# Moving the evacuation of the latent h2 transposes from the vector engine to the scalar engine, and regrouping the first context top-k passes around the first expert step

A Trainium2 kernel in raw Bass, reviewed for correctness before it was run.

## The reference

~~~python
import jax, jax.numpy as jnp
from jax import lax
import numpy as np
D_MODEL = 1024
BATCH = 1
SEQ = 128
DEPTH = 1
DEC_BATCH = 1
DEC_SEQ = 512
PAST_LEN = 128
GRID_W = 64
EPS = 1e-6
FOURIER_GROUPS = 8
FOURIER_GROUP_DIM = 128
FOURIER_DIM = FOURIER_GROUPS * FOURIER_GROUP_DIM
D_INNER = 2 * D_MODEL
HEAD_DIM = 64
N_HEADS = D_INNER // HEAD_DIM
N_GROUPS = 4
HEADS_PER_GROUP = N_HEADS // N_GROUPS
D_STATE = 128
GN = N_GROUPS * D_STATE
CONV_DIM = D_INNER + 2 * GN
CONV_W = 5
CHUNK = 128
COL_Z = FOURIER_DIM
COL_XBC = COL_Z + D_INNER
COL_DT = COL_XBC + CONV_DIM
COL_GATE = COL_DT + 2 * N_HEADS
D_IN_PROJ = COL_GATE + 2 * D_MODEL
PEER_HEADS = 8
N_KEYS = 128
N_EXPERTS = N_KEYS * N_KEYS
D_KEY = 256
HALF_KEY = D_KEY // 2
TOPK = 16
TOKEN_BLOCK = 128
kernel_name = 'hybrid_fnet_ssd_peer_diffusion_step'
def _rmsnorm(x, w):
    xf = x.astype(jnp.float32)
    y = xf * lax.rsqrt(jnp.mean(xf * xf, axis=-1, keepdims=True) + EPS)
    return (y * w.astype(jnp.float32)).astype(x.dtype)
def _grid_posemb(rows, dtype):
    r = jnp.repeat(jnp.arange(rows, dtype=jnp.float32), GRID_W)
    col = jnp.tile(jnp.arange(GRID_W, dtype=jnp.float32), rows)
    quarter = D_MODEL // 4
    omega = 1.0 / (10000.0 ** (jnp.arange(quarter, dtype=jnp.float32) / quarter))
    ar = r[:, None] * omega
    ac = col[:, None] * omega
    return jnp.concatenate([jnp.sin(ar), jnp.cos(ar), jnp.sin(ac), jnp.cos(ac)], axis=-1).astype(dtype)
def _fourier_mix(u):
    b, L, _ = u.shape
    ug = u.astype(jnp.float32).reshape(b, L, FOURIER_GROUPS, FOURIER_GROUP_DIM)
    f = jnp.fft.fft2(ug, axes=(1, 3), norm='ortho').real
    return f.reshape(b, L, FOURIER_DIM).astype(u.dtype)
def _centred_dwconv(u, w, bias):
    pad = CONV_W // 2
    L = u.shape[1]
    up = jnp.pad(u, ((0, 0), (pad, pad), (0, 0)))
    out = bias
    for k in range(CONV_W):
        out = out + up[:, k:k + L] * w[k]
    return out
def _ssd_scan(x, dt_raw, Bm, Cm, a_log, dt_bias, d_skip, h0):
    f32 = jnp.float32
    b, L = x.shape[:2]
    nc = L // CHUNK
    dt = jax.nn.softplus(dt_raw.astype(f32) + dt_bias.astype(f32))
    dA = dt * (-jnp.exp(a_log.astype(f32)))
    xf = x.astype(f32)
    xc = (xf * dt[..., None]).reshape(b, nc, CHUNK, N_GROUPS, HEADS_PER_GROUP, HEAD_DIM)
    dAc = dA.reshape(b, nc, CHUNK, N_GROUPS, HEADS_PER_GROUP)
    Bc = Bm.astype(f32).reshape(b, nc, CHUNK, N_GROUPS, D_STATE)
    Cc = Cm.astype(f32).reshape(b, nc, CHUNK, N_GROUPS, D_STATE)
    cs = jnp.cumsum(dAc, axis=2)
    lower = jnp.tril(jnp.ones((CHUNK, CHUNK), dtype=bool))[:, :, None, None]
    seg = cs[:, :, :, None] - cs[:, :, None, :]
    decay_in = jnp.exp(jnp.where(lower, seg, -jnp.inf))
    cb = jnp.einsum('bclgn,bcsgn->bclsg', Cc, Bc)
    y_diag = jnp.einsum('bclsg,bclsgr,bcsgrp->bclgrp', cb, decay_in, xc)
    decay_to_end = jnp.exp(cs[:, :, -1:] - cs)
    chunk_states = jnp.einsum('bctgn,bctgr,bctgrp->bcgrpn', Bc, decay_to_end, xc)
    chunk_decay = jnp.exp(cs[:, :, -1])
    def carry_state(h, inp):
        st, dec = inp
        return h * dec[..., None, None] + st, h
    h_init = h0.astype(f32).reshape(b, N_GROUPS, HEADS_PER_GROUP, HEAD_DIM, D_STATE)
    h_last, h_enter = lax.scan(carry_state, h_init,
                               (jnp.moveaxis(chunk_states, 1, 0), jnp.moveaxis(chunk_decay, 1, 0)))
    h_enter = jnp.moveaxis(h_enter, 0, 1)
    y_off = jnp.einsum('bctgn,bcgrpn,bctgr->bctgrp', Cc, h_enter, jnp.exp(cs))
    y = (y_diag + y_off).reshape(b, L, N_HEADS, HEAD_DIM) + d_skip.astype(f32)[:, None] * xf
    return y, h_last.reshape(b, N_HEADS, HEAD_DIM, D_STATE)
def _ssd_branch(u_z, u_xbc, u_dt, w_conv, b_conv, a_log, dt_bias, d_skip, w_norm, h0):
    b, L = u_xbc.shape[:2]
    xbc = jax.nn.silu(_centred_dwconv(u_xbc, w_conv, b_conv))
    x = xbc[..., :D_INNER].reshape(b, L, N_HEADS, HEAD_DIM)
    Bm = xbc[..., D_INNER:D_INNER + GN].reshape(b, L, N_GROUPS, D_STATE)
    Cm = xbc[..., D_INNER + GN:].reshape(b, L, N_GROUPS, D_STATE)
    rev = lambda t: jnp.flip(t, axis=1)
    y_f, h_f = _ssd_scan(x, u_dt[..., :N_HEADS], Bm, Cm, a_log[0], dt_bias[0], d_skip[0], h0[:, 0])
    y_b, h_b = _ssd_scan(rev(x), rev(u_dt[..., N_HEADS:]), rev(Bm), rev(Cm),
                         a_log[1], dt_bias[1], d_skip[1], h0[:, 1])
    y = (y_f + rev(y_b)).reshape(b, L, D_INNER)
    y = _rmsnorm(y * jax.nn.silu(u_z.astype(jnp.float32)), w_norm).astype(u_z.dtype)
    return y, jnp.stack([h_f, h_b], axis=1)
def _token_mixer(h, h0, w_in, w_conv, b_conv, a_log, dt_bias, d_skip, ssd_norm, w_fourier, w_ssd_out, w_out):
    b, L, _ = h.shape
    proj = h @ w_in
    a_out = _fourier_mix(proj[..., :FOURIER_DIM]) @ w_fourier
    s_y, h_fin = _ssd_branch(proj[..., COL_Z:COL_XBC], proj[..., COL_XBC:COL_DT], proj[..., COL_DT:COL_GATE],
                             w_conv, b_conv, a_log, dt_bias, d_skip, ssd_norm, h0)
    b_out = s_y @ w_ssd_out
    gates = jax.nn.sigmoid(proj[..., COL_GATE:].astype(jnp.float32)).reshape(b, L, 2, D_MODEL)
    merged = (gates[:, :, 0] * a_out.astype(jnp.float32) + gates[:, :, 1] * b_out.astype(jnp.float32)).astype(h.dtype)
    return merged @ w_out, h_fin
def _peer(h, w_query, sub_keys, expert_u, expert_v):
    shape = h.shape
    blocks = h.reshape(-1, TOKEN_BLOCK, D_MODEL)
    def block_fn(xb):
        t = xb.shape[0]
        q = (xb @ w_query).reshape(t, PEER_HEADS, 2, HALF_KEY)
        s = jnp.einsum('thik,hink->thin', q, sub_keys).astype(jnp.float32)
        v_half, i_half = lax.top_k(s, TOPK)
        cand = (v_half[:, :, 0, :, None] + v_half[:, :, 1, None, :]).reshape(t, PEER_HEADS, TOPK * TOPK)
        cand_idx = (i_half[:, :, 0, :, None] * N_KEYS + i_half[:, :, 1, None, :]).reshape(t, PEER_HEADS, TOPK * TOPK)
        top_v, top_pos = lax.top_k(cand, TOPK)
        idx = jnp.take_along_axis(cand_idx, top_pos, axis=-1)
        g = jax.nn.softmax(top_v, axis=-1)
        u = expert_u[idx]
        act = jax.nn.gelu(jnp.einsum('thkd,td->thk', u, xb).astype(jnp.float32))
        v = expert_v[idx]
        return jnp.einsum('thk,thkd->td', (g * act).astype(xb.dtype), v)
    return lax.map(block_fn, blocks).reshape(shape)
def _layer(x, cond, h0, lw):
    (w_ada, b_ada, n_mix_pre, n_mix_post, n_ffn_pre, n_ffn_post, w_in, w_conv, b_conv, a_log, dt_bias,
     d_skip, ssd_norm, w_fourier, w_ssd_out, w_out, peer_query, peer_sub_keys, peer_u, peer_v) = lw
    m = jax.nn.silu(cond.astype(jnp.float32)) @ w_ada.astype(jnp.float32) + b_ada.astype(jnp.float32)
    m = m.astype(x.dtype)[:, None, :]
    shift1, scale1, gate1, shift2, scale2, gate2 = jnp.split(m, 6, axis=-1)
    h = _rmsnorm(x, n_mix_pre) * (1 + scale1) + shift1
    mix, h_fin = _token_mixer(h, h0, w_in, w_conv, b_conv, a_log, dt_bias, d_skip, ssd_norm,
                              w_fourier, w_ssd_out, w_out)
    x = x + gate1 * _rmsnorm(mix, n_mix_post)
    h = _rmsnorm(x, n_ffn_pre) * (1 + scale2) + shift2
    x = x + gate2 * _rmsnorm(_peer(h, peer_query, peer_sub_keys, peer_u, peer_v), n_ffn_post)
    return x, h_fin
def setup_inputs(seed: int = 0) -> dict:
    key = jax.random.key(seed)
    ks = jax.random.split(key, 32)
    f32 = jnp.float32
    nrm = lambda k, shape, s: jax.random.normal(k, shape, f32) * s
    dt0 = jnp.exp(jax.random.uniform(ks[14], (DEPTH, 2, N_HEADS), f32, np.log(1e-3), np.log(1e-1)))
    return {
        'x_prompt': nrm(ks[0], (BATCH, SEQ, D_MODEL), 1.0),
        'x_sample': nrm(ks[1], (DEC_BATCH, DEC_SEQ, D_MODEL), 1.0),
        'state_ssd': nrm(ks[2], (DEC_BATCH, DEPTH, 2, N_HEADS, HEAD_DIM, D_STATE), 0.1),
        'c': nrm(ks[3], (DEC_BATCH, D_MODEL), 1.0),
        'c_ctx': nrm(ks[4], (D_MODEL,), 1.0),
        'w_ada': nrm(ks[5], (DEPTH, D_MODEL, 6 * D_MODEL), 0.3 * D_MODEL ** -0.5),
        'b_ada': nrm(ks[6], (DEPTH, 6 * D_MODEL), 0.02),
        'norm_mix_pre': 1.0 + nrm(ks[7], (DEPTH, D_MODEL), 0.02),
        'norm_mix_post': 1.0 + nrm(ks[8], (DEPTH, D_MODEL), 0.02),
        'norm_ffn_pre': 1.0 + nrm(ks[9], (DEPTH, D_MODEL), 0.02),
        'norm_ffn_post': 1.0 + nrm(ks[10], (DEPTH, D_MODEL), 0.02),
        'w_in': nrm(ks[11], (DEPTH, D_MODEL, D_IN_PROJ), D_MODEL ** -0.5),
        'w_conv': nrm(ks[12], (DEPTH, CONV_W, CONV_DIM), CONV_W ** -0.5),
        'b_conv': nrm(ks[13], (DEPTH, CONV_DIM), 0.02),
        'a_log': jnp.log(jax.random.uniform(ks[15], (DEPTH, 2, N_HEADS), f32, 1.0, 16.0)),
        'dt_bias': dt0 + jnp.log(-jnp.expm1(-dt0)),
        'd_skip': 1.0 + nrm(ks[16], (DEPTH, 2, N_HEADS), 0.1),
        'ssd_norm': 1.0 + nrm(ks[17], (DEPTH, D_INNER), 0.02),
        'w_fourier': nrm(ks[18], (DEPTH, FOURIER_DIM, D_MODEL), FOURIER_DIM ** -0.5),
        'w_ssd_out': nrm(ks[19], (DEPTH, D_INNER, D_MODEL), D_INNER ** -0.5),
        'w_out': nrm(ks[20], (DEPTH, D_MODEL, D_MODEL), D_MODEL ** -0.5),
        'peer_query': nrm(ks[21], (DEPTH, D_MODEL, PEER_HEADS * D_KEY), D_MODEL ** -0.5),
        'peer_sub_keys': nrm(ks[22], (DEPTH, PEER_HEADS, 2, N_KEYS, HALF_KEY), HALF_KEY ** -0.5),
        'peer_u': nrm(ks[23], (DEPTH, N_EXPERTS, D_MODEL), D_MODEL ** -0.5),
        'peer_v': nrm(ks[24], (DEPTH, N_EXPERTS, D_MODEL), D_MODEL ** -0.5),
    }
def reference(x_prompt, x_sample, state_ssd, c, c_ctx, w_ada, b_ada, norm_mix_pre, norm_mix_post,
              norm_ffn_pre, norm_ffn_post, w_in, w_conv, b_conv, a_log, dt_bias, d_skip, ssd_norm,
              w_fourier, w_ssd_out, w_out, peer_query, peer_sub_keys, peer_u, peer_v):
    rows = x_sample.shape[1] // GRID_W
    ctx = x_prompt
    lat = x_sample + _grid_posemb(rows, x_sample.dtype)[None]
    zero_state = jnp.zeros((x_prompt.shape[0], 2, N_HEADS, HEAD_DIM, D_STATE), jnp.float32)
    ctx_states = []
    for l in range(DEPTH):
        lw = (w_ada[l], b_ada[l], norm_mix_pre[l], norm_mix_post[l], norm_ffn_pre[l], norm_ffn_post[l],
              w_in[l], w_conv[l], b_conv[l], a_log[l], dt_bias[l], d_skip[l], ssd_norm[l],
              w_fourier[l], w_ssd_out[l], w_out[l], peer_query[l], peer_sub_keys[l], peer_u[l], peer_v[l])
        ctx, h_ctx = _layer(ctx, c_ctx[None, :], zero_state, lw)
        ctx_states.append(h_ctx.astype(x_prompt.dtype))
        lat, _ = _layer(lat, c, state_ssd[:, l], lw)
    y_prompt = ctx
    y_sample = lat
    new_state_ssd = jnp.stack(ctx_states, axis=1)
    return (y_prompt, y_sample, new_state_ssd)
_drawn_inputs = setup_inputs
def setup_inputs(seed=0):
    import zlib
    import numpy as np
    out = dict(_drawn_inputs(seed))
    spreads = {}
    factors = {'state_ssd': 3.555,
     'norm_mix_post': 4.766,
     'norm_ffn_post': 8.0,
     'd_skip': 2.868,
     'ssd_norm': 4.597}
    for name, (base, spread) in spreads.items():
        noise = np.random.default_rng([zlib.crc32(name.encode()), seed]).standard_normal(out[name].shape)
        drawn = base * np.exp(spread * noise) if base else spread * noise
        out[name] = __import__('jax').numpy.asarray(drawn.astype(out[name].dtype))
    for name, factor in factors.items():
        out[name] = (out[name] * factor).astype(out[name].dtype)
    return out
~~~

## The kernel before

This version passed the check below.

Parts that the change does not touch are left out, as marked.

~~~python
from contextlib import ExitStack, contextmanager
import numpy as np
import concourse.bass as bass
from concourse import mybir
from concourse.bass import ds
F32 = mybir.dt.float32
BF16 = mybir.dt.bfloat16
U32 = mybir.dt.uint32
I32 = mybir.dt.int32
ACT = mybir.ActivationFunctionType
ALU = mybir.AluOpType
AX = mybir.AxisListType
P = 128
D = 1024
KT = D // P
NT = 5
LAT = (NT - 1) * P
TOK = NT * P
HEADS, HD, NG = 32, 64, 4
HG = HEADS // NG
GC = HG * HD
DI = HEADS * HD
TAPS = 5
COL_Z, COL_X = 1024, 3072
COL_B, COL_C = COL_X + DI, COL_X + DI + NG * P
COL_DT = COL_X + DI + 2 * NG * P
COL_GATE = COL_DT + 2 * HEADS
D_IN = COL_GATE + 2 * D
PH, TOPK, NKEY = 8, 16, 128
EPS = 1e-6
GELU_C, GELU_A = float(np.sqrt(2 / np.pi)), 0.044715
NEG = -1e30
LOWEST = -3.0e38
NSLOT = 8
NS = NT * PH
SH1, SC1, GA1, SH2, SC2, GA2 = range(6)
JOB_ADA, JOB_XBC, JOB_U, JOB_FO, JOB_GA, JOB_GB, JOB_SO, JOB_WO, JOB_Q = (
    0, 12, 20, 24, 26, 30, 32, 36, 38)
JOB_Z = (22, 23, 28, 29)
Q_U, Q_FO, Q_GA, Q_GB, Q_SO, Q_WO = 0, 20, 30, 50, 60, 80
Q_Z = (10, 15, 40, 45)
G_GA, G_Z = 10, (0, 5, 20, 25)
T_NORM1, T_XB, T_Y, T_MERGE, T_NORM2 = 0, 10, 38, 58, 68
XB_UNITS = 7
BESIDE = {2: 3, 5: 4, 8: 5}
THIRDS = (0, 3, 6, KT)
COPY_AT = {u + 1: i for u, i in BESIDE.items()}
CONV_AT = {2: 2, 4: 3, 7: 4}
SILU_AT = {1: 0, 2: 1, 3: 2, 5: 3, 8: 4}
FOURIER_BESIDE = {0: 3, 1: 4, 2: 5, 3: 6, 4: 7, 6: 8, 8: 9}
TURN = (4, 3, 2, 1, 0)
STATES = [(1, 4), (1, 3), (1, 2), (1, 0), (0, 0), (0, 1), (0, 2), (0, 3)]
# ... lines 53 to 76 left out
def layer_kernel(nc, a, outs):
    y_out, st_out = outs
    with ExitStack() as ctx:
        def sb(name, shape, dt=F32):
            return ctx.enter_context(nc.sbuf_tensor(name, shape, dt))
        def sem(name):
            return ctx.enter_context(nc.semaphore(name))
        bank = [ctx.enter_context(nc.psum_tensor(f"bank{i}", [P, 512], F32)) for i in range(8)]
# ... lines 85 to 105 left out
        KB = 256
# ... lines 107 to 113 left out
        Y = at(52, NT * DI).rearrange("p (t c) -> p t c", t=NT)
# ... lines 115 to 120 left out
        BT, CT = at(114.5, TOK), at(117, TOK)
# ... lines 122 to 126 left out
        H = at(165.75, 8 * 512).rearrange("p (d s c) -> p d s c", d=2, s=4)
# ... lines 128 to 132 left out
        FT = at(102, KT * TOK).rearrange("p (k t) -> p k t", k=KT)
# ... lines 134 to 174 left out
        S = {}
# ... lines 176 to 179 left out
        NAMES = ("consts_in x_in pos_in w_free tm_full tm_free tr_full tr_free cond_ready ada_rows ada_done coef_ready "
# ... lines 181 to 194 left out
        CONSTS = ["shp", "cond", "ada_b", "norms", "ssd_norm", "conv_w", "conv_b", "a_log", "dt_bias", "d_skip"]
# ... lines 196 to 200 left out
        def _(sp):
            for nm in ("cst_out", "out_done"):
                sp.nop().then_inc(s(nm), 16)
            for dst, name in ((shp, "shp"), (cond, "cond"), (adab, "ada_b"), (norms, "norms"), (ssdn, "ssd_norm"),
                              (convw, "conv_w"), (convb, "conv_b")):
                sp.dma_start(dst[:], a[name]).then_inc(s("consts_in"), 16)
            for i, name in enumerate(("a_log", "dt_bias", "d_skip")):
                sp.dma_start(hrow[:, i, :], a[name].partition_broadcast(P)).then_inc(s("consts_in"), 16)
            def load(n, src, cols, first=False, k=KT, off=0):
# ... lines 210 to 212 left out
                dst = dst.rearrange("p (k c) -> p k c", k=k)[:, :, off:off + cols]
                sp.dma_start(dst, src).then_inc(w_in[n % 2 if isinstance(n, int) else load.slot], 16)
            wada = a["w_ada"].rearrange("(k p) n -> p k n", p=P)
            load(0, wada[:, :, 0:512], 512, True)
# ... lines 217 to 230 left out
            def group_states(g, next_weights):
                next_weights()
                wait_alone(sp, s("y_full"), g * 10 + 1)
                wait_alone(sp, s("tr_free"), g * XB_UNITS + T_XB)
                sp.dma_start(H[:, 0, 0, :], a["state"][0, :, ds(g * GC, GC)]).then_inc(s("h0_in"), 16)
                sp.dma_start(H[:, 1, 3, :], a["state"][1, :, ds(g * GC, GC)]).then_inc(s("h0_in"), 16)
# ... lines 237 to 267 left out
            for j in range(2):
                load(JOB_WO + j, wo[:, :, 512 * j:512 * j + 512], 512)
            sp.wait_ge(s("tr_free"), T_NORM2)
            sp.dma_start(x1, a["x"].rearrange("(t p) c -> p t c", p=P)).then_inc(s("x1_in"), 16)
            sp.dma_start(pos1, a["pos"].rearrange("(t p) c -> p t c", p=P)).then_inc(s("x1_in"), 16)
# ... lines 273 to 293 left out
        def _(pe):
# ... lines 295 to 319 left out
            def transpose_unit(u, blocks, bk=None):
                if not isinstance(u, int) or u >= 2:
                    pe.wait_ge(s("tr_free"), u - 1)
                b = bank[5 + (u % 2 if bk is None else bk)]
                for i, blk in enumerate(blocks):
                    last = nc.tensor.transpose(b[:, i * P:(i + 1) * P], blk, ident)
                last.then_inc(s("tr_full"), 1)
            for t in range(NT):
                pe.wait_ge(s("xn_ready"), t + 1)
                for h in range(2):
                    transpose_unit(T_NORM1 + 2 * t + h,
                                   [x0[:, t, (4 * h + i) * P:(4 * h + i + 1) * P] for i in range(4)])
            pe.wait_ge(s("tr_free"), T_XB)
            pe.wait_ge(s("wdt_in"), 16)
            pe.wait_ge(s("coef_ready"), 1)
# ... lines 335 to 384 left out
            def scan_group(g, overlap):
# ... lines 386 to 400 left out
                last.then_inc(s("cb_full"), 1)
                pe.wait_ge(s("tr_free"), g * XB_UNITS + T_XB + 7)
                for k, (d, c) in enumerate(STATES):
                    if k == 3:
# ... lines 405 to 520 left out
            job(JOB_GB + 1, Q_GB + 5, hT)
            pe.wait_ge(s("tr_free"), T_MERGE)
            for v in range(8):
                kind, who = divmod(v, 2)
# ... lines 525 to 538 left out
            for t in range(NT):
                for h in range(2):
                    transpose_unit(T_MERGE + 2 * t + h,
                                   [a_out[:, t, (4 * h + i) * P:(4 * h + i + 1) * P] for i in range(4)])
            pe.wait_ge(s("tr_free"), T_NORM2)
            for j in range(2):
                job(JOB_WO + j, Q_WO + 5 * j, mT)
# ... lines 546 to 550 left out
            turn_h2(0)
            pe.wait_ge(s("tr_free"), T_NORM2 + 2)
            pe.wait_ge(s("tm_free"), Q_WO + 10)
            for j in range(4):
# ... lines 555 to 607 left out
            pe.wait_ge(s("sc_free"), 4)
            pe.wait_ge(s("tr_free"), T_NORM2 + 10)
            zero_sums(0)
            for piece in range(2 * KT):
# ... lines 612 to 622 left out
        def _(act):
            for nm in ("pv_done", "fs_out"):
                act.nop().then_inc(s(nm), 1)
            A = nc.scalar.activation
# ... lines 627 to 630 left out
            def take_ada(n):
                act.wait_ge(s("w_free"), n + 1)
                A(adar[0:2, 512 * n:512 * n + 512], bank[n % 2][0:2, :], ACT.Copy).then_inc(s("ada_rows"), 1)
            for n in range(4):
                take_ada(n)
            sq = hT.rearrange("p k t -> p (k t)")
            for t in range(NT):
                act.wait_ge(s("x_ready"), t) if t else act.wait_ge(s("x_in"), 32)
                A(sq[:, t * D:(t + 1) * D], x0[:, t, :], ACT.Square, accum_out=stat[:, t:t + 1]).then_inc(s("ssq1"), 1)
                take_ada(4 + t)
# ... lines 641 to 653 left out
            def into_cin(g, i):
# ... lines 655 to 657 left out
                A(cin[:, i % 2, 2:130], bank[3][:, 0:P], ACT.Copy)
                A(cin[:, i % 2, 134:646], bank[2][:, :], ACT.Copy).then_inc(s("ch_free"), 1)
            def silu(g, i, first=False):
                act.wait_ge(s("conv_done"), g * 6 + i + 1)
                if i == 0 and not first:
                    act.wait_ge(s("tr_full"), g * XB_UNITS + T_XB)
                    act.wait_ge(s("cst_out"), g * 32 + 16)
                if i == 5:
                    act.wait_ge(s("y_full"), g * 10 + 1)
                dst = xs[:, i, :] if i < 4 else (BT, CT)[i - 4]
                A(dst[:, 0:P], acc[:, i % 2, 0:P], ACT.Silu)
                A(dst[:, P:TOK], acc[:, i % 2, 132:644], ACT.Silu).then_inc(s("silu_done"), 1)
            def take(q, dst, func, cols=512, **kw):
                act.wait_ge(s("tm_full"), q + 1)
                A(dst, bank[q % NT][:, 0:cols], func, **kw).then_inc(s("tm_free"), 1)
            def take_fourier(q):
                j, t = divmod(q, NT)
                act.wait_ge(s("tm_full"), q + 1)
                if q == 1:
                    act.wait_ge(s("cst_out"), NG * 32 + 16)
                A(Us[j][:, t, :], bank[2 + q % 2][:, :], ACT.Copy).then_inc(s("tm_free"), 1)
            def scan_exps(g, overlap):
                if overlap:
                    into_cin(g + 1, 0)
                silu(g, 5)
                if overlap:
                    into_cin(g + 1, 1)
                else:
                    act.wait_ge(s("tr_full"), g * XB_UNITS + T_XB + NT)
                    take_fourier(0)
                act.wait_ge(s("cb_full"), g + 1)
                A(cbT[:, 0:4, :], bank[4][:, :].rearrange("p (t c) -> p t c", t=4), ACT.Copy)
                A(cbT[:, 4, :], bank[7][:, 0:P], ACT.Copy).then_inc(s("cb_done"), 1)
                if overlap:
                    into_cin(g + 1, 2)
                for e in range(20):
                    u, d = divmod(e, 2)
                    c, hq = divmod(u, 2)
                    act.wait_ge(s("e_full"), g * 20 + e + 1)
                    if e >= 4:
# ... lines 698 to 729 left out
            for f in range(KT):
                act.wait_ge(s("d1_full"), f + 1)
                if f >= 2:
                    act.wait_ge(s("d2_full"), f - 1)
                A(Pq[:, f % 2, 0, 0:P], bank[7][:, 0:P], ACT.Copy)
                A(Pq[:, f % 2, 0, P:TOK], bank[5][:, :], ACT.Copy).then_inc(s("d1_act"), 1)
            for q in range(Q_FO, Q_FO + 10):
                j, t = divmod(q - Q_FO, NT)
                take(q, a_out[:, t, 512 * j:512 * j + 512], ACT.Copy)
            for n in range(10):
                gate(Q_GA + n, G_GA + n, ACT.Sigmoid)
# ... lines 741 to 749 left out
            for q in range(Q_GB, Q_GB + 10):
                j, t = divmod(q - Q_GB, NT)
                take(q, sB[:, t, 512 * j:512 * j + 512], ACT.Sigmoid)
            act.wait_ge(s("vary"), 1)
            A(stat[:, 30:35], stat[:, 30:35], ACT.Sqrt).then_inc(s("stdy"), 1)
            act.wait_ge(s("rstdy"), 1)
            act.wait_ge(s("ssqy"), 20)
            for n, q in enumerate(range(Q_SO, Q_SO + 20)):
                j, t = divmod(n, NT)
                if n >= 4:
                    act.wait_ge(s("mg_done"), n - 3)
                take(q, gt[:, n % 4, 0:256], ACT.Copy, 256, scale=stat[:, 30 + t:31 + t])
            def root(cols, var_sem, std_sem, n):
                act.wait_ge(s(var_sem), n)
                A(stat[:, cols], stat[:, cols], ACT.Sqrt).then_inc(s(std_sem), 1)
            def square_x1(t):
                act.wait_ge(s("x1_done"), t + 1)
                A(mix[:, t, :], x1[:, t, :], ACT.Square, accum_out=stat[:, 51 + t:52 + t]).then_inc(s("ssqn"), 1)
            for n, q in enumerate(range(Q_WO, Q_WO + 10)):
                j, t = divmod(n, NT)
                act.wait_ge(s("tm_full"), q + 1)
                if n == 0:
                    act.wait_ge(s("mg_done"), 20)
                    act.wait_ge(s("tm_free"), Q_WO)
                if n >= 4:
                    act.wait_ge(s("ssqm"), n - 3)
                A(gt[:, n % 4, :], bank[q % NT][:, :], ACT.Square,
                  accum_out=stat[:, 36 + 2 * t + j:37 + 2 * t + j]).then_inc(s("ssqm"), 1)
                take(q, mix[:, t, 512 * j:512 * j + 512], ACT.Copy)
                if n == NT:
                    root(slice(46, 47), "varm", "stdm", 1)
                if n == NT + 1:
                    square_x1(0)
                    root(slice(51, 52), "varn", "stdn", 1)
            root(slice(47, 51), "varm", "stdm", 2)
            for t in range(1, NT):
                square_x1(t)
            root(slice(52, 56), "varn", "stdn", 2)
            for j in range(4):
                act.wait_ge(s("ch_full"), 6 * NG + j + 1)
                if j == 0:
                    act.wait_ge(s("x1_done"), NT)
                A(qTc[:, 4 * j:4 * j + 4, :], bank[j % 2][:, :].rearrange("p (i t) -> p i t", i=4),
                  ACT.Copy).then_inc(s("ch_free"), 1)
            for u in range(4):
                act.wait_ge(s("sc_full"), u + 1)
                A(score[:, 3, 512 * u:512 * u + 512], bank[(2, 3, 4, 7)[u]][:, :], ACT.Copy).then_inc(s("sc_free"), 1)
            def take_queries(h):
                for i in range(2):
                    act.wait_ge(s("fq_full"), h * 2 + i + 1)
                    A(half_q[i], bank[2 + i][:, :], ACT.Copy).then_inc(s("fq_out"), 1)
            def take_scores(h):
                act.wait_ge(s("topk0_done"), h + 1)
                for i in range(2):
                    act.wait_ge(s("fs_full"), h * 2 + i + 1)
                    A(score[:, :, ds(h * 256 + P * i, P)], bank[4 + i][:, :].rearrange("p (t n) -> p t n", t=4),
                      ACT.Copy).then_inc(s("fs_out"), 1)
            def gates(t, h):
                n = t * PH * TOPK + h * TOPK
                act.wait_ge(s("u_used"), n + TOPK + 1)
                A(ex, d_tab[:, ds(n, TOPK)], ACT.Exp, accum_out=esum)
                A(ge, dots, ACT.Gelu_apprx_tanh).then_inc(s("ge_done"), 1)
            def spread(t, h):
                n = t * PH * TOPK + h * TOPK
                act.wait_ge(s("w_done"), t * PH + h + 1)
                for m in range(TOPK):
                    act.wait_ge(s("v_used"), n + (m - 2)) if m >= 4 else act.wait_ge(s("v_used"), n + 1)
                    A(diag[:, m % 4, :], ident, ACT.Copy, scale=w_tab[:, ds(n + m, 1)]).then_inc(s("diag_done"), 1)
            def tile_sum(t):
                act.wait_ge(s("v_used"), t * PH * TOPK + PH * TOPK + 1)
                act.wait_ge(s("out_done"), t * 16 + 16)
                for i in range(2):
                    last = A(pv[:, 512 * i:512 * i + 512], bank[i][:, :], ACT.Copy)
                last.then_inc(s("pv_full"), 1)
                act.wait_ge(s("pv_full"), t + 1)
                ch(A(h2sq, pv, ACT.Square, accum_out=pstat[:, 0:1]))
                A(pstat[:, 1:2], pstat[:, 0:1], ACT.Sqrt, bias=eps[:], scale=1.0 / D).then_inc(s("pv_done"), 1)
            act.wait_ge(s("w_free"), JOB_Q + 4)
            take_queries(0)
            take_scores(0)
            gates(0, 0)
            with act.Fori(0, PH - 1) as h:
                spread(0, h)
                gates(0, h + 1)
                take_queries(h + 1)
                take_scores(h + 1)
            spread(0, PH - 1)
            tile_sum(0)
            with ch.loop(NT - 1, 1) as i:
                with act.Fori(0, PH) as h:
# ... lines 840 to 843 left out
        def _(pool):
            TT = nc.gpsimd.tensor_tensor
            with pool.Fori(0, NG) as g:
# ... lines 847 to 849 left out
                for k, (d, c) in enumerate(STATES):
                    if k < 4:
                        wait_alone(pool, s("tr_free"), g * XB_UNITS + T_XB + TURN.index(c) + 1)
                    TT(xd[:, k, :].rearrange("p (r w) -> p r w", r=HG), x8[c],
                       dtd[:, c, ds(g * HG + 32 * d, HG)].unsqueeze(2).broadcast_to([P, HG, HD]),
                       ALU.mult).then_inc(s("xd_ready"), 1)
                def decay_dt(u):
                    c, hq = divmod(u, 2)
                    wait_alone(pool, s("e_done"), g * 20 + 2 * u + 2)
                    eb = Ee[:, 2 * (u % 2) + 1]
# ... lines 860 to 870 left out
            nc.gpsimd.memset(eps[:], EPS)
            def rows_of(kind, m, step):
                slots, ins, used, table, idx = ((urow, u_in, "u_used", a["peer_u"], idx_u),
                                                (vrow, v_in, "v_used", a["peer_v"], idx_v))[kind]
                if isinstance(step, int) and step == 0 and m < NSLOT:
                    pass
                else:
                    wait_alone(pool, s(used), step * TOPK + (m - NSLOT + 2))
                nc.gpsimd.indirect_dma_start(
                    slots[m % NSLOT], None, table,
# ... lines 881 to 887 left out
            for m in range(TOPK):
                rows_of(0, m, 0)
            def both(step, parity, nxt, first_tile=False):
                if first_tile:
                    pool.wait_ge(s("topk0_done"), nxt + 1)
                else:
                    pool.wait_ge(s("topk_done"), nxt - PH + 1)
                pool.wait_ge(s("u_used"), step * TOPK + 1)
                pool.wait_ge(s("v_used"), step * TOPK - TOPK + 1) if not isinstance(step, int) else None
                nc.gpsimd.tensor_copy(idx_u[1 - parity], idx_tab[:, ds(nxt * TOPK, TOPK)])
                pch(nc.gpsimd.tensor_copy(idx_v[parity], idx_tab[:, ds(step * TOPK, TOPK)]))
                for m in range(TOPK):
                    rows_of.parity = 1 - parity
                    rows_of(0, m, nxt)
                    rows_of.parity = parity
                    rows_of(1, m, step)
            pool.wait_ge(s("tr_free"), T_NORM2 + 10)
            both(0, 0, 1, True)
            with pch.loop((PH - 2) // 2, 2) as i:
# ... lines 907 to 917 left out
        def _(dve):
            for nm in ("y_free", "u_used"):
                dve.nop().then_inc(s(nm), 1)
            V = nc.vector
            TT, TS, STT, CP = V.tensor_tensor, V.tensor_scalar, V.scalar_tensor_tensor, V.tensor_copy
# ... lines 923 to 928 left out
            V.memset(zerob[:], 0.0)
            CP(maskb[:], shp[:, 4:6, :]).then_inc(s("identb_ready"), 1)
            TT(dsum[:], hrow[:, 2, 0:HEADS], hrow[:, 2, HEADS:], ALU.add)
            dve.wait_ge(s("x_in"), 32)
# ... lines 933 to 952 left out
            for t in range(NT):
                who = 1 if t else 0
                for h in range(2):
                    u = T_NORM1 + 2 * t + h
                    dve.wait_ge(s("tr_full"), u + 1)
                    for i in range(4):
                        k = 4 * h + i
                        last = TS(hT[:, k, t * P:(t + 1) * P], bank[5 + u % 2][:, i * P:(i + 1) * P],
                                  scl[:, 0, k, who:who + 1], mod[:, SH1 * 8 + k, who:who + 1], ALU.mult, ALU.add)
                    last.then_inc(s("tr_free"), 1)
            dve.wait_ge(s("dt_full"), 1)
            dve.wait_ge(s("nega"), 1)
# ... lines 965 to 997 left out
            def scan_group(g, overlap):
                CP(dAg[:, :, 0, :], dA[:, :, ds(g * HG, HG)])
                CP(dAg[:, :, 1, :], dA[:, :, ds(g * HG + 32, HG)]).then_inc(s("dAg_ready"), 1)
                for n, t in enumerate(TURN):
                    dve.wait_ge(s("tr_full"), g * XB_UNITS + T_XB + n + 1)
                    CP(xtok[:, t, :], bank[5 + n % 2][:, :]).then_inc(s("tr_free"), 1)
                convolve(g, 5)
                dve.wait_ge(s("tr_full"), g * XB_UNITS + T_XB + 6)
                CP(Btok[:, 0:4, :], bank[6][:, :].rearrange("p (t c) -> p t c", t=4)).then_inc(s("tr_free"), 1)
                dve.wait_ge(s("tr_full"), g * XB_UNITS + T_XB + 7)
                CP(Btok[:, 4, :], bank[5][:, 0:P]).then_inc(s("tr_free"), 1)
                if overlap:
                    convolve(g + 1, 0)
                r8 = lambda ap: ap.rearrange("p (r w) -> p r w", r=HG)
                per_head = lambda table, c, d: table[:, c, ds(g * HG + 32 * d, HG)].unsqueeze(2).broadcast_to([P, HG, HD])
                dve.wait_ge(s("h0_in"), g * 32 + 32)
                dve.wait_ge(s("tr_free"), g * XB_UNITS + T_XB + 7)
                for k, (d, c) in enumerate(STATES):
                    if c:
# ... lines 1017 to 1022 left out
                    else:
                        dve.wait_ge(s("st_full"), g * 8 + k + 1)
                        CP(cst[:, d, :], bank[k % 2][:, :]).then_inc(s("st_free"), 1)
                    if k == 2 and overlap:
                        convolve(g + 1, 1)
                def chunk_out(c):
# ... lines 1029 to 1031 left out
                    if c:
# ... lines 1033 to 1036 left out
                        ch(TT(yc, yc, yt, ALU.add))
                    else:
                        ch(CP(yc, xD))
                    TT(yc, yc, bank[5 + c % 2][:, :], ALU.add).then_inc(s("y_free"), 1)
                dve.wait_ge(s("cb_done"), g + 1)
                for u in range(2 * NT):
                    c, hq = divmod(u, 2)
                    ef, eb = Ee[:, 2 * (u % 2)], Ee[:, 2 * (u % 2) + 1]
                    dve.wait_ge(s("e_done"), g * 20 + 2 * u + 1)
# ... lines 1046 to 1071 left out
            for f in range(KT):
                dve.wait_ge(s("d1_full"), f + 1)
                if f >= 2:
                    dve.wait_ge(s("d2_full"), f - 1)
                CP(Pq[:, f % 2, 1, 0:P], bank[4][:, 0:P])
                CP(Pq[:, f % 2, 1, P:TOK], bank[6][:, :]).then_inc(s("d1_dve"), 1)
                if f:
                    dve.wait_ge(s("d2_full"), f)
                    CP(FT[:, f - 1, 0:P], bank[2 + (f - 1) % 2][:, 0:P])
                    CP(FT[:, f - 1, P:TOK], bank[(f - 1) % 2][:, :]).then_inc(s("d2_free"), 1)
            dve.wait_ge(s("d2_full"), KT)
            CP(FT[:, KT - 1, 0:P], bank[2 + (KT - 1) % 2][:, 0:P])
            CP(FT[:, KT - 1, P:TOK], bank[(KT - 1) % 2][:, :]).then_inc(s("d2_free"), 1)
            for n in range(10):
                j, t = divmod(n, NT)
                dve.wait_ge(s("tm_free"), Q_GA + n + 1)
                ao = a_out[:, t, 512 * j:512 * j + 512]
                TT(ao, ao, gt[:, (G_GA + n) % 4, :], ALU.mult).then_inc(s("gt_used"), 1)
            def turned_y(j):
                for t in range(NT):
                    u = T_Y + 5 * j + t
                    dve.wait_ge(s("tr_full"), u + 1)
                    for i in range(4):
                        last = TS(yT[:, 4 * j + i, t * P:(t + 1) * P], bank[5 + u % 2][:, i * P:(i + 1) * P],
                                  ssdn[:, 4 * j + i:4 * j + i + 1], None, ALU.mult)
                    last.then_inc(s("tr_free"), 1)
            turned_y(0)
            times_z(2)
# ... lines 1100 to 1106 left out
            V.reciprocal(stat[:, 30:35], stat[:, 30:35]).then_inc(s("rstdy"), 1)
            for u in range(16):
                v_, h = divmod(u, 2)
                dve.wait_ge(s("row_full"), u + 1)
                CP(rows[:, v_, 512 * h:512 * h + 512], bank[6 + h][:, :]).then_inc(s("row_free"), 1)
            for n in range(20):
                j, t = divmod(n, NT)
                dve.wait_ge(s("tm_free"), Q_SO + n + 1)
                o = slice(256 * j, 256 * j + 256)
                g_ = gt[:, n % 4, 0:256]
                ch(TT(g_, g_, sB[:, t, o], ALU.mult))
                TT(a_out[:, t, o], a_out[:, t, o], g_, ALU.add).then_inc(s("mg_done"), 1)
            for u in range(10):
                t, h = divmod(u, 2)
                dve.wait_ge(s("tr_full"), T_MERGE + u + 1)
                CP(mT[:, 4 * h:4 * h + 4, t * P:(t + 1) * P],
                   bank[5 + (T_MERGE + u) % 2][:, :].rearrange("p (k t) -> p k t", k=4)).then_inc(s("tr_free"), 1)
            def norm_mix(first, end, turn):
                ssq = stat[:, 36:46].rearrange("p (t j) -> p t j", j=2)
                cols = stat[:, 46 + first:46 + end]
                ch(TT(cols, ssq[:, first:end, 0], ssq[:, first:end, 1], ALU.add))
                rstd(cols, D, "stdm", "varm", turn)
                ch(V.reciprocal(cols, cols))
                for t in range(first, end):
                    ch(STT(mix[:, t, :], mix[:, t, :], stat[:, 46 + t:47 + t], rows[:, 1 if t else 0, :],
                           ALU.mult, ALU.mult))
                    TT(x1[:, t, :], x1[:, t, :], mix[:, t, :], ALU.add).then_inc(s("x1_done"), 1)
            def norm_x1(first, end, turn):
                dve.wait_ge(s("ssqn"), end)
                rstd(stat[:, 51 + first:51 + end], D, "stdn", "varn", turn)
                ch(V.reciprocal(stat[:, 51 + first:51 + end], stat[:, 51 + first:51 + end]))
            dve.wait_ge(s("x1_in"), 32)
            dve.wait_ge(s("row_free"), 16)
            dve.wait_ge(s("ssqm"), NT + 1)
            dve.wait_ge(s("tm_free"), Q_WO + NT + 1)
            norm_mix(0, 1, 1)
            norm_x1(0, 1, 1)
            ch(STT(mix[:, 0, :], x1[:, 0, :], stat[:, 51:52], rows[:, 2, :], ALU.mult, ALU.mult))
            TT(h2c, mix[:, 0, :], rows[:, 4, :], ALU.add).then_inc(s("h2_ready"), 1)
            for t in range(1, NT):
                last = TT(x1[:, t, :], x1[:, t, :], pos1[:, t - 1, :], ALU.add)
            ch(last)
            def turned_h2(t):
                for h in range(2):
                    u = T_NORM2 + 2 * t + h
                    dve.wait_ge(s("tr_full"), u + 1)
                    dst = h2T[:, 4 * h:4 * h + 4, (t - 1) * P:t * P] if t else h2Tc[:, 4 * h:4 * h + 4, :]
                    CP(dst, bank[5 + u % 2][:, :].rearrange("p (k t) -> p k t", k=4)).then_inc(s("tr_free"), 1)
            turned_h2(0)
            dve.wait_ge(s("ssqm"), 10)
            dve.wait_ge(s("tm_free"), Q_WO + 10)
            norm_mix(1, NT, 2)
            norm_x1(1, NT, 2)
            for t in range(1, NT):
                ch(STT(h2[:, t, :], x1[:, t, :], stat[:, 51 + t:52 + t], rows[:, 3, :], ALU.mult, ALU.mult))
                TT(h2[:, t, :], h2[:, t, :], rows[:, 5, :], ALU.add).then_inc(s("h2_ready"), 1)
            def best16(vals, idx, src, src2):
                ch(V.max(vals[:, 0:8], src), wait_alone)
                V.max_index(idx[:, 0:8], vals[:, 0:8], src)
                ch(V.match_replace(src2, vals[:, 0:8], src, LOWEST), wait_alone)
                ch(V.max(vals[:, 8:16], src2), wait_alone)
                ch(V.max_index(idx[:, 8:16], vals[:, 8:16], src2), wait_alone)
            def top(slot, n, h, done="topk_done"):
                ch(CP(sw, score[:, slot:slot + 1, ds(h * 256, 256)].rearrange("p t (h n) -> p (t h) n", h=2)
                      if isinstance(slot, int) else score[:, ds(slot, 1), ds(h * 256, 256)].rearrange("p t (h n) -> p (t h) n", h=2)), wait_alone)
                for half in range(2):
                    best16(v16[:, 16 * half:16 * half + 16], i16[:, 16 * half:16 * half + 16],
                           sw[:, half, :], sw2[:, half, :])
                CP(i16f, i16)
                ch(TT(cand.rearrange("p (a b) -> p a b", a=TOPK),
                      v16[:, 0:16].unsqueeze(2).broadcast_to([P, 16, 16]),
                      v16[:, 16:32].unsqueeze(1).broadcast_to([P, 16, 16]), ALU.add), wait_alone)
                best16(tv, tp, cand, cand2)
                TS(d_tab[:, ds(n, TOPK)], tv, tv[:, 0:1], None, ALU.subtract)
                TS(tij[:, 0:16], tp, 4, None, ALU.logical_shift_right)
                ch(TS(tij[:, 16:32], tp, 15, None, ALU.bitwise_and))
                ch(CP(tijf, tij))
                ch(TT(eq, iota16.unsqueeze(1).broadcast_to([P, 32, 16]), tijf.unsqueeze(2).broadcast_to([P, 32, 16]),
                      ALU.is_equal))
                e4 = eq.rearrange("p (h k) n -> p h k n", h=2)
                ch(TT(e4, e4, i16f.rearrange("p (h n) -> p h n", h=2).unsqueeze(2).broadcast_to([P, 2, 16, 16]),
                      ALU.mult))
                ch(V.tensor_reduce(pick, eq, AX.X, ALU.add))
                STT(idx_tab[:, ds(n, TOPK)], pick[:, 0:16], float(NKEY), pick[:, 16:32],
                    ALU.mult, ALU.add).then_inc(s(done), 1)
            TOP = 1 + 8 + 1 + 4 + 1 + 1 + 1 + 1 + 1
            def step(t, h, tops):
                n = t * PH + h
                for m in range(TOPK):
                    dve.wait_ge(u_in[m % NSLOT], n * 32 + 16 * (m // NSLOT + 1))
                    V.tensor_tensor_reduce(out=urow[m % NSLOT], in0=urow[m % NSLOT], in1=h2c, scale=1.0,
                                           scalar=0.0, op0=ALU.mult, op1=ALU.add,
                                           accum_out=dots[:, m:m + 1]).then_inc(s("u_used"), 1)
                    if m in tops:
                        tops[m]()
                dve.wait_ge(s("ge_done"), n + 1)
                ch(V.reciprocal(erec, esum))
                STT(w_tab[:, ds(n * TOPK, TOPK)], ge, erec, ex, ALU.mult, ALU.mult).then_inc(s("w_done"), 1)
            def top_context(h):
                top(3, h * TOPK, h, "topk0_done")
            def top_first_latents(h):
                dve.wait_ge(s("fs_out"), h * 2 + 3)
                top(0, (h + PH) * TOPK, h)
            def after_half(t, h):
                return {8: lambda: top(t, ((t + 1) * PH + h) * TOPK, h)}
            def tile_of(t):
                ch(CP(h2c, x1[:, ds(t, 1), :].rearrange("p t c -> p (t c)")))
                ch(STT(h2c, h2c, stat[:, ds(t + 51, 1)], rows[:, 3, :], ALU.mult, ALU.mult))
                ch(TT(h2c, h2c, rows[:, 5, :], ALU.add))
            def result(t, who):
                dve.wait_ge(s("pv_done"), t + 2)
                ch(V.reciprocal(pstat[:, 2:3], pstat[:, 1:2]))
                ch(STT(pv, pv, pstat[:, 2:3], rows[:, 6 + who, :], ALU.mult, ALU.mult))
                TT(pv, pv, x1[:, ds(t, 1), :].rearrange("p t c -> p (t c)"), ALU.add).then_inc(s("out_ready"), 1)
            dve.wait_ge(s("h2_ready"), NT)
            dve.wait_ge(s("ssqn"), NT)
            dve.wait_ge(s("sc_free"), 4)
            top_context(0)
            for t in range(1, NT):
                turned_h2(t)
            top_context(1)
            step(0, 0, {4: lambda: top_context(2)})
            with ch.loop(PH - 3, 2 * TOP + 1) as h:
                step(0, h + 1, {4: lambda: top_context(h + 3), 11: lambda: top_first_latents(h)})
            with ch.loop(2, TOP + 1) as h:
                step(0, h + (PH - 2), {8: lambda: top_first_latents(h + (PH - 3))})
            top_first_latents(PH - 1)
            tile_of(1)
            step(1, 0, after_half(1, 0))
            result(0, 0)
            with ch.loop(PH - 1, TOP + 1) as h:
                step(1, h + 1, after_half(1, h + 1))
            with ch.loop(2, 3 + (TOP + 1) + 2 + (PH - 1) * (TOP + 1)) as i:
                tile_of(i + 2)
                step(i + 2, 0, after_half(i + 2, 0))
                result(i + 1, 1)
                with ch.loop(PH - 1, TOP + 1) as h:
                    step(i + 2, h + 1, after_half(i + 2, h + 1))
            tile_of(NT - 1)
            step(NT - 1, 0, {})
            result(NT - 2, 1)
            with ch.loop(PH - 1, 1) as h:
                step(NT - 1, h + 1, {})
            result(NT - 1, 1)
def shape_constants():
    f = np.float32
    i = np.arange(P)
    shp = np.zeros((P, 7, P), f)
    shp[:, 0] = np.eye(P)
    shp[:, 1] = i[:, None] <= i[None, :]
    shp[:, 2] = i[:, None] >= i[None, :]
    shp[:, 3] = 1
    shp[:, 6] = i[None, :]
    shp[:, 4] = np.where(i[:, None] <= i[None, :], 0, NEG)
    shp[:, 5] = np.where(i[:, None] >= i[None, :], 0, NEG)
    ang = 2 * np.pi * ((i[:, None] * i[None, :]) % P) / P
    chm = np.stack([np.cos(ang), np.sin(ang), -np.sin(ang)], 1) / np.sqrt(P)
    l = np.arange(LAT)
    angl = 2 * np.pi * ((l[:, None] * l[None, :]) % LAT) / LAT
    quarter = D // 4
    omega = (1.0 / (f(10000.0) ** (np.arange(quarter, dtype=f) / f(quarter)))).astype(f)
    ar = (l // 64).astype(f)[:, None] * omega
    ac = (l % 64).astype(f)[:, None] * omega
    pos = np.concatenate([np.sin(ar), np.cos(ar), np.sin(ac), np.cos(ac)], -1)
    return {"shp": shp, "chm": chm.astype(f), "posc": (np.cos(angl) / np.sqrt(LAT)).astype(f),
            "poss": (np.sin(angl) / np.sqrt(LAT)).astype(f), "pos": pos.astype(f)}
def layout(i):
    cols = lambda v, n: np.ascontiguousarray(np.asarray(v).reshape(n, P).T)
    i = {k: np.asarray(v) for k, v in i.items()}
    out = dict(shape_constants())
# ... lines 1277 to 1293 left out
def kernel(**inputs):
# ... lines 1295 to 1298 left out
    args = {k: nc.dram_tensor(f"in_{k}", v.shape, mybir.dt.from_np(v.dtype), kind="ExternalInput").ap()
            for k, v in arrays.items()}
    outs = (nc.dram_tensor("y_out", (TOK, D), F32, kind="ExternalOutput").ap(),
            nc.dram_tensor("state_out", (2, P, DI), F32, kind="ExternalOutput").ap())
# ... lines 1303 to 1308 left out
~~~

## The change

The eight PSUM units that hold the transposed `h2` of the four latent tiles are now copied into `h2T` by the scalar engine, right after it has taken the context scores. The vector engine keeps only the two context units that go into `h2Tc`. With those copies gone, the vector engine goes from `top_context(0)` directly into `step(0, 0)` and runs `top_context(1)` and `top_context(2)` between its expert dot products. The latent query projection can then start earlier, and the first gathered expert rows are used sooner.

~~~diff
--- before.py
+++ after.py
@@ -793,8 +793,13 @@
                   ACT.Copy).then_inc(s("ch_free"), 1)
             for u in range(4):
                 act.wait_ge(s("sc_full"), u + 1)
                 A(score[:, 3, 512 * u:512 * u + 512], bank[(2, 3, 4, 7)[u]][:, :], ACT.Copy).then_inc(s("sc_free"), 1)
+            for u in range(T_NORM2 + 2, T_NORM2 + 10):
+                t, h = divmod(u - T_NORM2, 2)
+                act.wait_ge(s("tr_full"), u + 1)
+                A(h2T[:, 4 * h:4 * h + 4, (t - 1) * P:t * P],
+                  bank[5 + u % 2][:, :].rearrange("p (k t) -> p k t", k=4), ACT.Copy).then_inc(s("tr_free"), 1)
             def take_queries(h):
                 for i in range(2):
                     act.wait_ge(s("fq_full"), h * 2 + i + 1)
                     A(half_q[i], bank[2 + i][:, :], ACT.Copy).then_inc(s("fq_out"), 1)
@@ -1145,15 +1150,12 @@
             TT(h2c, mix[:, 0, :], rows[:, 4, :], ALU.add).then_inc(s("h2_ready"), 1)
             for t in range(1, NT):
                 last = TT(x1[:, t, :], x1[:, t, :], pos1[:, t - 1, :], ALU.add)
             ch(last)
-            def turned_h2(t):
-                for h in range(2):
-                    u = T_NORM2 + 2 * t + h
-                    dve.wait_ge(s("tr_full"), u + 1)
-                    dst = h2T[:, 4 * h:4 * h + 4, (t - 1) * P:t * P] if t else h2Tc[:, 4 * h:4 * h + 4, :]
-                    CP(dst, bank[5 + u % 2][:, :].rearrange("p (k t) -> p k t", k=4)).then_inc(s("tr_free"), 1)
-            turned_h2(0)
+            for h in range(2):
+                dve.wait_ge(s("tr_full"), T_NORM2 + h + 1)
+                CP(h2Tc[:, 4 * h:4 * h + 4, :],
+                   bank[5 + (T_NORM2 + h) % 2][:, :].rearrange("p (k t) -> p k t", k=4)).then_inc(s("tr_free"), 1)
             dve.wait_ge(s("ssqm"), 10)
             dve.wait_ge(s("tm_free"), Q_WO + 10)
             norm_mix(1, NT, 2)
             norm_x1(1, NT, 2)
@@ -1221,12 +1223,9 @@
             dve.wait_ge(s("h2_ready"), NT)
             dve.wait_ge(s("ssqn"), NT)
             dve.wait_ge(s("sc_free"), 4)
             top_context(0)
-            for t in range(1, NT):
-                turned_h2(t)
-            top_context(1)
-            step(0, 0, {4: lambda: top_context(2)})
+            step(0, 0, {2: lambda: top_context(1), 11: lambda: top_context(2)})
             with ch.loop(PH - 3, 2 * TOP + 1) as h:
                 step(0, h + 1, {4: lambda: top_context(h + 3), 11: lambda: top_first_latents(h)})
             with ch.loop(2, TOP + 1) as h:
                 step(0, h + (PH - 2), {8: lambda: top_first_latents(h + (PH - 3))})
~~~

## The check

The check is the build for the chip, then a run in the instruction-level simulator with its race detector on. The run must end, and the outputs must be finite and agree with the reference within bounds. The ways it can end:

A. it passes
B. a data race: two accesses to the same memory (SBUF, PSUM or DRAM) that nothing orders, a PSUM bank conflict among them
C. a semaphore race: a wait that different increments can meet, or an increment or clear that is not ordered with a wait and can change what the wait sees
D. deadlock or hang: instructions wait on each other for ever, whether the build finds the cycle, the simulator stops, or the run times out
E. NaN or inf turns up in an output or on the way
F. wrong values: finite, but they differ from the reference by more than the check allows
G. a read of memory that was never written or still holds another tile's data, or an access out of bounds
H. the build refuses the kernel: no space, an operand or instruction that the hardware rules do not allow, or a check of the builder such as low-precision accumulation
I. the chip stops the program with an error

## The review, before the run

**`tr_free`, which now has two producers.** `T_NORM2` is 68. The vector engine makes increments 1 to 70, the last two from the `h2Tc` copies. The scalar engine makes 71 to 78, from `range(T_NORM2 + 2, T_NORM2 + 10)`.

An increment of the second group could only disturb a wait if it could come before number 70. PE runs `pe.wait_ge(s("tr_free"), T_NORM2 + 2)` straight after `turn_h2(0)`, before any latent transpose. The scalar engine's first increment needs `tr_full` at 71, so it follows that wait. The total of 78 still matches the `T_NORM2 + 10` waits of PE and Pool.

**Banks 5 and 6.** Unit 70 maps to bank 5 and unit 71 to bank 6, the same as PE's `bank[5 + u % 2]`. PE reuses a bank for unit u after `tr_free >= u - 1`, when unit u-2 has been read. The vector engine's last read of these banks is unit 69, ordered by the wait at 70. Later latent scores go to banks 4 and 5, behind PE's waits on `sc_free` 4 and `tr_free` 78.

**Deadlock between scores and transposes.** The scalar engine waits for `sc_full` 4 before `tr_full` 71. If PE needed unit 70 released before the scores were issued, this would hang. The old vector code also waited for `sc_free` 4 before releasing unit 70, so PE's unchanged order cannot need that. `h2_ready` depends on `stdm` and `stdn`, which the scalar engine supplies earlier in its program.

**`h2T`: the place that deserves the least trust.** Its address is not shown, and it may overlay dead data.
- The scalar engine's own earlier squares into `mix` and `gt` are closed by `root(slice(52, 56), "varn", "stdn", 2)`. The vector engine raises `varn` to 2 only after `ssqn` reaches 5.
- PE's reads of `qTc` are closed by `sc_full` 4.
- The vector engine's uses of `mix` and `pos1` precede `h2_ready` 2, which PE must see before it turns tile 1.
- After that, and before `step(0, 0)`, the vector engine touches `h2`, `x1`, `rows`, `stat` and the top-k scratch. All but `h2` stay in use while PE still reads `h2T`, and `h2` was live beside `h2T` in the old version too.

**Work on the vector engine that can now run before the transposes end.** `top_context(1)` uses the scratch that `top_context(0)` already used before the transposes. `urow` was already filled by Pool before its `tr_free` 78 wait. `dots` is newly written early. It would matter only if it overlaid `h2`, which is unlikely for a [P, 16] buffer but cannot be seen.

**Other waits that implied vector progress.** `tr_free` 78 no longer proves that `top_context(0)` is done. Pool also waits for `topk0_done >= 2` in `both(0, 0, 1, True)`. `take_scores(0)` waits for `topk0_done >= 1` before it overwrites slot 3, columns 0 to 255. `top_context(1)` and `top_context(2)` read columns 256 to 767, which are disjoint.

**Gather pipeline, step 0.** `u_used` starts at 1. Row 8 waits for 2, after the first dot product, so rows 8 to 15 flow. Pool's prefetch for step 1 needs `topk0_done` 2, which comes after m = 2. The next needs 3, which comes after m = 11. `gates(0, 0)` needs `u_used` 17, which needs nothing from later steps. No cycle is found.

**Chain counts.** The removed copies contain no `ch` call. Before the first loop there are still three tops and one reciprocal. The loop constants `2 * TOP + 1` and `TOP + 1` fit unchanged bodies.

**Shapes and numerics.** u - 68 runs from 2 to 9, so t is 1 to 4 and h is 0 or 1. The destination and source are both [P, 4, 128], the same form as the `qTc` copy. All 512 columns of all eight k blocks are written. A scalar Copy replaces a vector copy of fp32 PSUM values, and Copy needs no other activation table. No use of `turned_h2` remains in the code shown.

A 0.89, B 0.05, C 0.015, D 0.02, E 0.003, F 0.01, G 0.005, H 0.005, I 0.002
Forecast: A

## The result

The version passed the check.

## Which parts matter

Each of these was run through the same check:

- the change without its part at lines 797 to 797 (from `def take_queries(h):`) of the kernel before: deadlocked ("DeadlockException: Deadlock detected! / simulate(): machine quiescent with 25 timeline(s) still parked — deadlock: /   core 0 I-242: parked on SemWait { wait: SyncWait { sync_type: semaphore, id: 175, ant_name: Some("fs_full"), wait_mode: sem_ge_reg, wait_value: None, wait_reg: Some("SP_tmp_239") }, receive_overhead_ns: 0 }")
- the change without its part at lines 1149 to 1155 (from `def turned_h2(t):`) of the kernel before: passed the check

## Why

The version passed, so the race detector reported no unordered access and no wait was left unmet in the simulated run. The riskiest places hold for these reasons.

**`tr_free` with two producers.** `T_NORM2` is 68. The vector engine makes increments 1 to 70, the last two being the `h2Tc` copies. The scalar engine makes 71 to 78 from `range(T_NORM2 + 2, T_NORM2 + 10)`.

PE waits with `pe.wait_ge(s("tr_free"), T_NORM2 + 2)` after `turn_h2(0)`, and the scalar engine's first copy waits for `tr_full` 71. There is a second order as well. The scalar engine first passes `root(slice(52, 56), "varn", "stdn", 2)`, and the vector engine reaches `norm_x1(1, NT, 2)` only after its `h2Tc` copies. So 70 always comes before 71, and the two producers never contend for one value.

Keeping the old vector loop beside the new scalar loop would give 86 increments against waits written for 78 (not run).

**The scalar loop as the sole source of 71 to 78.** One run left this loop out, with the rest of the change kept, and it deadlocked. In PE's program the latent transposes come first. By `pe.wait_ge(s("tr_free"), u - 1)`, unit 72 needs 71 if it goes through `transpose_unit`. The printed `T_NORM2 + 10` wait comes later. In Pool's program, `pool.wait_ge(s("tr_free"), T_NORM2 + 10)` stands before `both(0, 0, 1, True)`. Without the loop the count stays at 70, so 78 is out of reach for both.

The tool names a wait on `fs_full` as one of 25 parked timelines. That fits a PE that never gets to its later work, but the lines that raise `fs_full` are left out. The named wait is therefore more likely a consequence than the origin.

**Place of the loop in the scalar program.** It follows the last `root` and the four `sc_full` copies. A latent transpose needs a latent row of `h2`, which needs `stdm` and `stdn` at 2 from those `root` calls. Placed above `root(slice(52, 56), "varn", "stdn", 2)`, the loop would wait for a transpose that needs a signal standing behind it, which is a deadlock (not run). Following the scores adds no new need, because the old vector code also waited for `sc_free` 4 before it released unit 70.

**Banks 5 and 6.** `bank[5 + u % 2]` is the same formula on both sides, and units 70 to 77 are read in PE's order. A range that started at `T_NORM2` would take in the context units as well: t would be 0, the column slice of `h2T` would be `-P:0`, and `tr_free` would get two increments too many (not run).

**Vector work moved earlier.** `step(0, 0)` no longer follows the eight copies. Pool's prefetch needs `topk0_done` 2, which `top_context(1)` raises after m = 2. For rows 8 to 15 of step 0 the printed part of `rows_of` adds one wait, on `u_used`, which the dot products raise. `take_scores(0)` needs `topk0_done` 1 and overwrites columns 0 to 255 of slot 3, while the later context passes read other columns.

**The context copies.** The version with `def turned_h2(t)` and `turned_h2(0)` put back also passed. That part is only a restatement: with t = 0 the old function makes the same two copies.

The evidence does not settle which single wait is necessary, nor the moved `top_context` calls by themselves. The addresses of `h2T`, `h2` and `dots` are not printed. No timing is shown, so the gain in speed is unknown.

## On a chip

On a chip the scalar and vector engines may run at other relative speeds than in the simulated run, and the Trainium skill's page "PSUM — Partial Sum Buffer" says that two engines in one bank and quadrant at once raise an error and mostly give wrong data. The semaphore order argued from the code should keep banks 5 and 6 apart at any speed, but no chip run is shown.

## The review in hindsight

The forecast was right. Two steps decided it. The first was the split of the count: "The vector engine makes increments 1 to 70" and the scalar engine "makes 71 to 78", with the total unchanged for the waits of PE and Pool. The run without the scalar loop bears this out, since nothing else supplies those eight increments.

The second was the deadlock argument that "The old vector code also waited for `sc_free` 4 before releasing unit 70". That used the passing version as proof about PE code that is not printed.

The review closed the producer order with PE's wait alone. The scalar engine's own `varn` wait is a second order for the same thing. The review cited that line, but only for buffer reuse. This does not alter the result.

The doubt about overlaid addresses was fairly kept as a doubt. The race detector found no conflict there, though the layout itself remains unseen.

## What to carry to other kernels

When a PSUM evacuation moves to another engine, recount the free semaphore over both producers and show that no wait on it can be met by different increments, here because the first engine's last increment comes before the second engine's first. Then check where the moved loop stands in its new program: every signal from that engine that the loop's input depends on must be given earlier in that program. Here, leaving out the moved copies stopped the machine, and the named parked wait was on a different semaphore, so look upstream of the wait that the tool prints.
